# A change to a kernel

A Trainium2 kernel in Tile. Each change is traced through the code before it is run; then its result is given, and at the end why.

## The inputs

From the reference program:

~~~python
D_MODEL = 2048
BATCH = 1
SEQ = 512
DEPTH = 1
DEC_BATCH = 8
DEC_SEQ = 1
PAST_LEN = 4096
PAGE_SIZE = 128
MIX_WIDTH = D_MODEL
DN_WIDTH = MIX_WIDTH // 2
DN_HEADS = 8
DN_HEAD_DIM = DN_WIDTH // DN_HEADS
CONV_W = 4
CHUNK = 64
POOL_WIDTH = MIX_WIDTH - DN_WIDTH
POOL_WINDOWS = (2, 4, 8, 16)
N_POOL_GROUPS = len(POOL_WINDOWS)
POOL_GROUP = POOL_WIDTH // N_POOL_GROUPS
POOL_BUF = max(POOL_WINDOWS) - 1
D_FF = -(-8 * D_MODEL // (3 * 256)) * 256
IN_COLS = 4 * DN_WIDTH + 2 * DN_HEADS + POOL_WIDTH
EPS = 1e-6
kernel_name = "hymba_gdn_pool_decoder_step"
_drawn_inputs = setup_inputs
def setup_inputs(seed: int = 0) -> dict:
    key = jax.random.key(seed)
    ks = jax.random.split(key, 20)
    f32 = jnp.float32
    def nrm(k, shape, scale):
        return jax.random.normal(k, shape, f32) * scale
    x_prompt = nrm(ks[0], (BATCH, SEQ, D_MODEL), 1.0)
    x_sample = nrm(ks[1], (DEC_BATCH, DEC_SEQ, D_MODEL), 1.0)
    state_delta = nrm(ks[2], (DEPTH, DEC_BATCH, DN_HEADS, DN_HEAD_DIM, DN_HEAD_DIM), DN_HEAD_DIM ** -0.5)
    state_conv = nrm(ks[3], (DEPTH, DEC_BATCH, CONV_W - 1, 3 * DN_WIDTH), 1.0)
    state_pool = nrm(ks[4], (DEPTH, DEC_BATCH, POOL_BUF, POOL_WIDTH), 1.0)
    norm_mix = 1.0 + nrm(ks[5], (DEPTH, D_MODEL), 0.02)
    w_in = nrm(ks[6], (DEPTH, D_MODEL, IN_COLS), D_MODEL ** -0.5)
    conv_w = nrm(ks[7], (DEPTH, CONV_W, 3 * DN_WIDTH), CONV_W ** -0.5)
    a_log = jnp.log(jax.random.uniform(ks[8], (DEPTH, DN_HEADS), f32, 1.0, 16.0))
    dt = jnp.exp(jax.random.uniform(ks[9], (DEPTH, DN_HEADS), f32, math.log(1e-3), math.log(1e-1)))
    dt_bias = dt + jnp.log(-jnp.expm1(-dt))
    dn_norm = 1.0 + nrm(ks[10], (DEPTH, DN_HEAD_DIM), 0.02)
    w_pool = nrm(ks[11], (DEPTH, N_POOL_GROUPS, POOL_GROUP, POOL_GROUP), POOL_GROUP ** -0.5)
    pool_scale = 1.0 + nrm(ks[12], (DEPTH, POOL_WIDTH), 0.1)
    w_out = nrm(ks[13], (DEPTH, MIX_WIDTH, D_MODEL), (2 * DEPTH * MIX_WIDTH) ** -0.5)
    norm_ffn = 1.0 + nrm(ks[14], (DEPTH, D_MODEL), 0.02)
    w_gate_up = nrm(ks[15], (DEPTH, D_MODEL, 2 * D_FF), D_MODEL ** -0.5)
    w_down = nrm(ks[16], (DEPTH, D_FF, D_MODEL), (2 * DEPTH * D_FF) ** -0.5)
    norm_final = 1.0 + nrm(ks[17], (D_MODEL,), 0.02)
    return {"x_prompt": x_prompt, "x_sample": x_sample,
            "state_delta": state_delta, "state_conv": state_conv, "state_pool": state_pool,
            "norm_mix": norm_mix, "w_in": w_in, "conv_w": conv_w, "a_log": a_log,
            "dt_bias": dt_bias, "dn_norm": dn_norm, "w_pool": w_pool, "pool_scale": pool_scale,
            "w_out": w_out, "norm_ffn": norm_ffn, "w_gate_up": w_gate_up, "w_down": w_down,
            "norm_final": norm_final}
def setup_inputs(seed=0):
    import zlib
    import numpy as np
    out = dict(_drawn_inputs(seed))
    spreads = {}
    factors = {'dn_norm': 8.0, 'norm_ffn': 5.457, 'norm_final': 2.816}
    for name, (base, spread) in spreads.items():
        noise = np.random.default_rng([zlib.crc32(name.encode()), seed]).standard_normal(out[name].shape)
        drawn = base * np.exp(spread * noise) if base else spread * noise
        out[name] = __import__('jax').numpy.asarray(drawn.astype(out[name].dtype))
    for name, factor in factors.items():
        out[name] = (out[name] * factor).astype(out[name].dtype)
    return out
~~~

## The kernel

This version passes the check below. Parts that the changes do not touch are left out, as marked.

~~~python
from contextlib import ExitStack
import concourse.bass as bass
import concourse.tile as tile
from concourse import mybir
from concourse._compat import with_exitstack
from concourse.masks import make_identity
F32 = mybir.dt.float32
F32R = mybir.dt.float32r
I32 = mybir.dt.int32
AF = mybir.ActivationFunctionType
ALU = mybir.AluOpType
AX = mybir.AxisListType
PSUM = bass.MemoryType.PSUM
DRAM = bass.MemoryType.DRAM
P = 128
D = 2048
KT = D // P
NB = 8
SEQ = 512
NTOK = NB + SEQ
H = 8
NCH = 4
FF = 5632
FT = FF // P
# ... lines 25 to 27 left out
HALF = NTOK // 2
FP = FT // 2
SIZES = (7, 7, 8)
HG = 8
# ... lines 32 to 37 left out
class Weave:
    def __init__(self):
        self.tracks, self.wait, self.now = ([], [], [], []), [0] * 4, 0
    def add(self, task, track=0, delay=0):
        self.tracks[track].append((task, self.now + delay))
    def step(self):
# ... lines 44 to 56 left out
def decoder_kernel(ctx, tc, x_prompt, x_sample, state_delta, state_conv, state_pool, norm_mix, w_in,
# ... lines 58 to 61 left out
    te, act, dve, pool, sp = nc.tensor, nc.scalar, nc.vector, nc.gpsimd, nc.sync
    const = ctx.enter_context(tc.tile_pool(name="const", bufs=1))
    dram = ctx.enter_context(tc.tile_pool(name="dram", bufs=1, space=DRAM))
    ps_mm = ctx.enter_context(tc.tile_pool(name="ps_mm", bufs=3, space=PSUM))
    ps_dn = ctx.enter_context(tc.tile_pool(name="ps_dn", bufs=5, space=PSUM))
    wpl = ctx.enter_context(tc.tile_pool(name="wpl", bufs=3))
    xs_ = ExitStack()
    xpl = xs_.enter_context(tc.tile_pool(name="xpl", bufs=1))
    mpl = ctx.enter_context(tc.tile_pool(name="mpl", bufs=1, side="right"))
# ... lines 71 to 92 left out
    mixa = mpl.tile([P, 8, NTOK], F32, name="mixa")
    mixb = mpl.tile([P, 8, NTOK], F32, name="mixb")
    mix = [mixa[:, k, :] for k in range(8)] + [mixb[:, k, :] for k in range(8)]
# ... lines 96 to 99 left out
    a_d = dram.tile([FP, P, 8, HALF], F32, name="a_d")
    weave = Weave()
    def granule(view, k0, n, mcols, parts=None):
        raw = wpl.tile([P, HG * P], F32, tag="raw", name="raw")
        hi = wpl.tile([P, HG * P], F32R, tag="hi", name="hi")
        lo = wpl.tile([P, HG * P], F32R, tag="lo", name="lo")
        f = n * mcols
        def load(ks=slice(0, n)):
            sp.dma_start(raw[:, :f].rearrange("p (k c) -> p k c", k=n)[:, ks, :], view[:, k0 + ks.start:k0 + ks.stop, :])
        def cut(eng, r=slice(0, f)):
            if eng is act:
                act.copy(hi[:, r], raw[:, r])
            else:
                dve.tensor_tensor(lo[:, r], raw[:, r], hi[:, r].bitcast(F32), op=ALU.subtract)
# ... lines 114 to 122 left out
    def weights(view, K, parts=None):
# ... lines 124 to 127 left out
        for n in sizes:
            hi, lo = granule(view, k0, n, P, parts)
# ... lines 130 to 135 left out
    def step(acc, w, hi, lo, ci, k):
# ... lines 137 to 141 left out
    def product(w, hi, lo, evict, skew=SKEW):
# ... lines 143 to 160 left out
        dve.tensor_tensor(lo, src, hi.bitcast(F32), op=ALU.subtract)
    def part(hk, half, k0=0, k1=8):
        return (mixa, mixb)[hk][:, k0:k1, HALF * half:HALF * half + HALF]
    def subtract(dst, a, b):
# ... lines 165 to 214 left out
    with tc.tile_pool(name="ph0", bufs=2) as ph0, tc.high_priority(offset=10 * AHEAD), tc.manual_schedule():
# ... lines 216 to 225 left out
        def square_sums(ti, eng, cols=slice(0, D), j=0):
            src, out = xts[ti][:, cols], ss0[:, 2 * ti + j:2 * ti + j + 1]
# ... lines 228 to 247 left out
        class Block:
# ... lines 249 to 254 left out
            def turn(self, ts=(0, 1)):
                if 0 in ts:
                    self.pt = pst()
                for kk in range(2):
                    for t in ts:
                        c = 256 * kk + P * t
                        te.transpose(self.pt[:, c:c + P],
                                     xts[1 + 2 * self.ci + t][:, (self.k + kk) * P:(self.k + kk + 1) * P], ident)
            def fetch(self, eng):
                pt = self.pt.rearrange("p (k c) -> p k c", k=2)
                if eng is act:
                    act.copy(self.raw, pt)
                else:
                    dve.tensor_copy(self.raw, pt)
            def high(self):
                for kk in range(2):
                    act.activation(self.hi[:, kk, :], self.raw[:, kk, :], AF.Copy, scale=nmix(self.k + kk))
            def low(self):
                for kk in range(2):
                    dve.scalar_tensor_tensor(self.lo[:, kk, :], self.raw[:, kk, :], nmix(self.k + kk),
                                             self.hi[:, kk, :].bitcast(F32), op0=ALU.mult, op1=ALU.subtract)
# ... lines 276 to 280 left out
        raw3 = wpl.tile([P, HG * P], F32, tag="raw", name="raw")
        hi3, lo3 = (ph0.tile([P, HG * P], F32R, name=f"{x}3", bufs=1) for x in ("hi", "lo"))
# ... lines 283 to 310 left out
        def first(ci, j):
# ... lines 312 to 431 left out
    with ExitStack() as p1:
# ... lines 433 to 435 left out
        def d1tile(tag, shape, name, dtype=F32):
            return (pre if tag == "ext" else d1).tile(shape, dtype, tag=tag, name=name, bufs=BUFS[tag])
        def scratch(*tags):
            width = {"nb": 1024, "u": 1024}
# ... lines 440 to 634 left out
        def query_rows(h, qT):
# ... lines 636 to 639 left out
            rows = d.rearrange("(i p) (j f) -> j p i f", p=32, j=4)
# ... lines 641 to 643 left out
        def output_columns(h, on):
# ... lines 645 to 649 left out
            rows = d.rearrange("c (i p) (j q) -> j p (c i) q", p=32, q=32)
# ... lines 651 to 719 left out
        def delta(h, qT, vT):
# ... lines 721 to 760 left out
            S = None
            for c in range(NCH):
# ... lines 763 to 779 left out
                S2 = d1tile("S", [P, P], "S")
# ... lines 781 to 786 left out
                S = S2
# ... lines 788 to 813 left out
        def sample_norms():
# ... lines 815 to 842 left out
            for ut in utfs:
                uf = ut.rearrange("p a c j -> p (a c j)")
                pool.memset(uf, 0.0)
                for half in range(2):
                    j, z = len(smp["cols"]), uf[:, 512 * half:512 * half + 512]
                    src = kqf[:, j:2 * H * 4:4, :]
# ... lines 849 to 902 left out
        def conv_out():
            for half in range(2):
                pt = pst()
                te.transpose(pt[:96, 0:P], ccs[:, 4 * half:4 * half + 4, :].rearrange("p b t -> p (b t)"), ident)
                st = d1tile("st", [P, P], "st")
# ... lines 908 to 914 left out
            st = d1tile("st", [P, P], "st")
# ... lines 916 to 924 left out
        def pool_tile(t, operands):
# ... lines 926 to 930 left out
            def evict(ci, c0, c1, acc):
# ... lines 932 to 934 left out
                else:
                    normed_out(pe0[:, 15 + 256:15 + 512], acc, 264, NTOK, 264)
# ... lines 937 to 940 left out
            while d < win:
                lo = 15 - (win - 2 * d)
                nxt = d1tile("g3", [P, 528], "pes")
                dve.tensor_tensor(nxt[:, lo:527], cur[:, lo:527], cur[:, lo - d:527 - d], op=ALU.add)
# ... lines 945 to 947 left out
            pw = d1tile("s2", [P, NTOK], "pw")
            dve.scalar_tensor_tensor(pw[:, NB:NTOK], cur[:, 15:527], 1.0 / win, pe0[:, 15:527],
                                     op0=ALU.mult, op1=ALU.subtract)
            dve.tensor_tensor(pw[:, 0:NB], spv[:, :, t], pcs[:, :, t], op=ALU.add)
            dve.scalar_tensor_tensor(pw[:, 0:NB], pw[:, 0:NB], 1.0 / win, pcs[:, :, t],
                                     op0=ALU.mult, op1=ALU.subtract)
            hi, lo = operands(t)
            split(hi, lo, pw)
        def pool_mix(gi, dh, dl):
            hi, lo = granule(wpv[:, gi], 0, 2, 256)
            yield 1
            for mo in range(2):
                w = [(hi[:, k, mo * P:(mo + 1) * P], lo[:, k, mo * P:(mo + 1) * P]) for k in range(2)]
                m = 8 + 2 * gi + mo
                for ci, (c0, c1) in enumerate(CHUNKS):
                    acc = {ci: pst()[:, :c1 - c0]}
                    for k in range(2):
                        step(acc, w, dh, dl, ci, k)
                    with tc.high_priority(offset=AHEAD):
                        act.activation(mix[m][:, c0:c1], acc[ci], AF.Copy, scale=pscale(m - 8))
                    yield 1
        def pool_out():
            pt = pst()
            te.transpose(pt[:64, 0:P], pcs.rearrange("p b t -> p (b t)"), ident)
            st = d1tile("st", [P, P], "st")
            dve.tensor_copy(st[:64, :], pt[:64, 0:P])
            for b in range(NB):
                act.dma_start(np_sample[0, b, 14, :].rearrange("(t p) -> t p", p=P), st[8 * b:8 * b + 8, :])
            yield 1
            pt = pst()
            te.transpose(pt[:120, 0:P], pcp.rearrange("p j t -> p (j t)"), ident)
            st = d1tile("st", [P, P], "st")
            dve.tensor_copy(st[:120, :], pt[:120, 0:P])
            sp.dma_start(np_prompt[0, 0].rearrange("j (t p) -> (j t) p", p=P), st[:120, :])
        def qv_tiles(h):
            utf = utfs[h % 2].rearrange("p a c j -> p (a c) j")
            for q in range(4):
                r = slice(32 * q, 32 * q + 32)
                sp.dma_start(utf[r, :, r], ud_d[h, q].rearrange("a c s j -> s (a c) j"))
# ... lines 987 to 993 left out
        for b in range(2):
            for h in range(4 * b, 4 * b + 4):
                qkv_tile(1, h, mixb[:, h % 4, 0:SEQ],
                         {0: ext_first, 1: ext_second}.get(h))
# ... lines 998 to 1012 left out
        def operands(t):
            gi = t // 2
            if gi not in splits:
                tags = ("ext", "ext") if gi == 3 else (("aq", "vs"), ("qts", "xt_"))[gi % 2]
                dh = [d1tile(x, [P, NTOK], "dh", F32R) for x in tags]
                dl = [d1tile("kd", [P, NTOK], "dl", F32R) for _ in range(2)]
# ... lines 1019 to 1025 left out
        order = [*range(8), 14, 15, 12, 13, 10, 11, 8, 9]
        subtract(part(0, 1), part(0, 1), part(0, 0))
        for k in order[:14]:
            split(xhk[k], xlk[k], mix[k])
        w = weights(w_out[0].rearrange("(k p) c -> p k c", p=P)[:, :, 8 * P:9 * P], KT)
        acc_out = [ps_mm.tile([P, HALF], F32, tag="mm", name="mm") for _ in range(3)]
        def step_out(i, half):
            k = order[i]
            (wh, wl), c = w[k], slice(HALF * half, HALF * half + HALF)
# ... lines 1035 to 1039 left out
        for i in range(KT + SKEW):
            if i == 14:
                weave.finish(1)
                for k in order[14:]:
                    split(xhk[k], xlk[k], mix[k])
# ... lines 1045 to 1048 left out
            weave.step()
        mixed_t3 = mixed(2, 8), mixed(0, 2)
    pres.close()
    c1s.close()
    def stacked(name, bufs=1, side="left"):
        stack = ExitStack()
        return stack, stack.enter_context(tc.tile_pool(name=name, bufs=bufs, side=side, reuse_waits="tile"))
    f12s, f12 = stacked("f12", side="right")
    def form_tiles(pool_, name):
        return tuple(pool_.tile([P, 8, HALF], F32R, name=name + x) for x in "hl")
    b11, b21 = form_tiles(f12, "b11"), form_tiles(f12, "b21")
    t4s, t4p = stacked("t4p", side="right")
    sc0s, sc0 = stacked("sc0", side="right")
    p2as, p2a = stacked("p2a", side="right")
    sqa = p2a.tile([P, NTOK], F32, name="sqa")
    rb2 = p2a.tile([P, NTOK], F32, name="rb2")
    p2s, p2 = stacked("p2", side="right")
    cm = p2.tile([P, 3, HALF], F32, name="cmo")
    wov = w_out[0].rearrange("(k p) c -> p k c", p=P)
    forms = {"B11": (xh[:, 0:8, 0:HALF], xl[:, 0:8, 0:HALF]), "B21": (xh[:, 8:16, 0:HALF], xl[:, 8:16, 0:HALF]),
             "B22": (xh[:, 8:16, HALF:], xl[:, 8:16, HALF:]), "T1": (xh[:, 0:8, HALF:], xl[:, 0:8, HALF:]),
             "T2": b11, "T3": b21, "T4": form_tiles(t4p, "t4o")}
    wgv = w_gate_up[0].rearrange("(k p) c -> p k c", p=P)
    FORM = {"M1": ("A11", "B11"), "M2": ("A12", "B21"), "M3": ("S4", "B22"), "M4": ("A22", "T4"),
# ... lines 1073 to 1082 stand in the diff
        t = t[:, :src.shape[1] * P]
        sp.dma_start(t.rearrange("p (k c) -> p k c", c=P), src)
        return t
    def cut_raw(raw, pool_=wpl):
        n = raw.shape[1]
        hi = pool_.tile([P, HG * P], F32R, tag="hi", name="hi")[:, :n]
        lo = pool_.tile([P, HG * P], F32R, tag="lo", name="lo")[:, :n]
        act.copy(hi, raw)
        dve.tensor_tensor(lo, raw, hi.bitcast(F32), op=ALU.subtract)
        return [x.rearrange("p (k c) -> p k c", c=P) for x in (hi, lo)]
    def passes(acc, w, form, start=True, stop=True, ks=None):
        (wh, wl), (xf, xg) = w, forms[form]
        for k in ks or range(wh.shape[1]):
            te.matmul(acc, wh[:, k, :], xf[:, k, :], start=start and k == 0, stop=False)
            te.matmul(acc, wh[:, k, :], xg[:, k, :], start=False, stop=False)
            te.matmul(acc, wl[:, k, :], xf[:, k, :], start=False, stop=stop and k == wh.shape[1] - 1)
# ... lines 1099 to 1108 stand in the diff
                             "S1": ("S2", "A11", "A11", ALU.add), "S4": ("A12", "S2", "A12", ALU.subtract)}[name]
            r[name] = r[dst]
            dve.tensor_tensor(r[name], r[a], r[b], op=op)
        def multiply(self, n):
            self.bank[n] = self.take()
            w, form = FORM[n]
            k0 = 0
            for k, task in self.between.get(n, ()):
                if k > k0:
                    passes(self.bank[n], self.w[w], form, stop=False, ks=range(k0, k))
                task()
                k0 = k
            passes(self.bank[n], self.w[w], form, ks=range(k0, self.w[w][0].shape[1]))
        def take(self):
            return pst()[:, :HALF]
        def combine(self, n):
            m1, u2, u3 = (cm[:, q, :] for q in range(3))
            b = self.bank
            if n == "M1":
                act.copy(m1, b[n])
            elif n == "M6":
                dve.tensor_tensor(u2, m1, b[n], op=ALU.add)
                dve.tensor_tensor(u3, u2, b["M7"], op=ALU.add)
                self.out(1, 0, u3, b["M4"])
            elif n == "M5":
                self.out(1, 1, u3, b[n])
                dve.tensor_tensor(u2, u2, b[n], op=ALU.add)
            elif n == "M2":
                self.out(0, 0, m1, b[n])
            elif n == "M3":
                self.out(0, 1, u2, b[n])
        def plain(self, hook):
            w = self.w
            a, (b0, *c) = [pst()[:, :HALF] for _ in range(2)], [pst()[:, :HALF] for _ in range(3)]
            passes(a[0], w["A11"], "B11")
            passes(a[1], w["A21"], "B11")
            hook(0)
            for i in range(2):
                act.copy(cm[:, i, :], a[i])
            passes(b0, w["A12"], "B21")
            passes(c[0], w["A11"], "T1", stop=False)
            self.cut("A22")
            hook(1)
            self.out(0, 0, cm[:, 0, :], b0)
            passes(c[1], w["A21"], "T1", stop=False)
            hook(2)
            passes(c[0], w["A12"], "B22", start=False)
            b1 = pst()[:, :HALF]
            passes(b1, w["A22"], "B21")
            hook(3)
            self.out(0, 1, cm[:, 0, :], c[0])
            self.out(1, 0, cm[:, 1, :], b1)
            passes(c[1], w["A22"], "B22", start=False)
            hook(4)
            self.out(1, 1, cm[:, 1, :], c[1])
    class LastPair(Pair):
        def __init__(self, view, to, done):
            super().__init__(view, None)
            self.to, self.done = to, done
        def take(self):
            return ps_mm.tile([P, HALF], F32, tag="mm", name="mm")
        def add(self, name):
            r = self.raw
            a, b, dst, op = {"S3": ("A11", "A21", "A21", ALU.subtract), "S2": ("A22", "S3", "S3", ALU.subtract),
                             "S1": ("S2", "A11", "A11", ALU.add), "S4": ("A12", "S2", "S2", ALU.subtract)}[name]
            r[name] = r[dst]
            dve.tensor_tensor(r[name], r[a], r[b], op=op)
        def combine(self, n):
            m1, u2, u3 = (cm[:, q, :] for q in range(3))
            p = self.bank[n]
            def add(x, a, b=None):
                dve.tensor_tensor(x, a, x if b is None else b, op=ALU.add)
            if n == "M1":
                act.copy(m1, p)
                add(self.to(0, 0), m1)
            elif n == "M7":
                add(u3, p, m1)
            elif n == "M6":
                add(u3, p)
                add(u2, p, m1)
                add(self.to(1, 1), u3)
                add(self.to(1, 0), u3)
            elif n == "M5":
                add(self.to(1, 1), p)
                self.done(1, 1)
                add(u2, p)
                add(self.to(0, 1), u2)
                self.done(None, 1)
            elif n == "M3":
                add(self.to(0, 1), p)
                self.done(0, 1)
            elif n == "M2":
                add(self.to(0, 0), p)
                self.done(0, 0)
            elif n == "M4":
# ... lines 1204 to 1210 stand in the diff
            j = i % 7
            hook(q, j)
            if q + 1 < len(pairs):
                swap = q + 2 == len(pairs) and order is FIRST
                name = {0: "A21", 2: "A11", 3: "A12" if swap else "A22", 4: "A22" if swap else "A12"}.get(j)
# ... lines 1216 to 1222 stand in the diff
            if name and (name != "S4" or lastly):
                p.cut(name, pool_)
            if name4 == "S4" or name4[:1] == "S" and lastly:
                p4.add(name4)
            pairs[q].multiply(n)
            pairs[q].combine(n)
            if name == "S4" and not lastly:
                p.cut(name, pool_)
    def gate_out(i, half, a, b):
        c = slice(HALF * half, HALF * half + HALF)
        dve.tensor_tensor(sg[:, i, c], a, b, op=ALU.add)
        act.activation(sg[:, i, c], sg[:, i, c], AF.Silu)
    def up_out(i, half, a, b):
        dve.tensor_tensor(quarters[:, 4 + 2 * i + half, :], a, b, op=ALU.add)
    def ffn_pair(fp, up):
        return Pair(lambda i, j: wgv[:, 8 * j:8 * j + 8, up * FF + (2 * fp + i) * P:up * FF + (2 * fp + i + 1) * P],
                    up_out if up else gate_out)
    gu = [ffn_pair(fp, up) for fp in range(FP) for up in range(2)]
    def gated(fp):
        dve.tensor_tensor(quarters[:, 0:4, :], quarters[:, 4:8, :],
                          sg.rearrange("p i (h c) -> p (i h) c", h=2), op=ALU.mult)
    def to_dram(fp):
        q = quarters
        pool.tensor_tensor(q[:, 4:8:2, :], q[:, 1:4:2, :], q[:, 0:2, :], op=ALU.subtract)
        pool.tensor_tensor(q[:, 5, :], q[:, 3, :], q[:, 4, :], op=ALU.subtract)
        pool.tensor_tensor(q[:, 7, :], q[:, 2, :], q[:, 5, :], op=ALU.subtract)
        pool.dma_start(a_d[fp], q)
    def sample_state(i):
        h, hf = divmod(i, 2)
        bs = slice(4 * hf, 4 * hf + 4)
# ... lines 1253 to 1258 left out
        yield
# ... lines 1260 to 1265 left out
        yield
    ctx.enter_context(tc.manual_schedule())
    def roots(half):
        pn = pst()
        for j, t0 in enumerate((0, P, HALF - P)):
# ... lines 1271 to 1278 left out
    def diagonals(rv):
        dg = p2a.tile([P, HALF], F32, tag="dg", name="dg", bufs=1)
        for j, (t0, n) in enumerate(((0, P), (P, P), (2 * P, HALF - 2 * P))):
            dve.tensor_scalar(dg[:, t0:t0 + n], ident[:, P - n:P], rv[:, j:j + 1], None, op0=ALU.mult)
        return dg
    def spread(half, dg):
        pb = pst()[:, :HALF]
        te.matmul(pb, ones, dg, start=True, stop=True)
        act.copy(rb2[:, HALF * half:HALF * half + HALF], pb)
# ... lines 1288 to 1294 left out
    def mix_t1(k0, k1, eng=dve):
        x = part(0, 0, k0, k1)
        eng.tensor_tensor(x, part(0, 1, k0, k1), x, op=ALU.subtract)
    def cut_form(name, src, k0=0, k1=8):
        hi, lo = forms[name]
        cuts = [slice(k, k + 2) for k in range(k0, k1, 2)]
        for r in cuts:
            act.copy(hi[:, r, :], src[:, r, :])
        for r in cuts:
            dve.tensor_tensor(lo[:, r, :], src[:, r, :], hi[:, r, :].bitcast(F32), op=ALU.subtract)
    clock, ready, weigh = [0], [], []
    def out_pair(m0):
        def out(i, half, a, b):
            x = mix[m0 + i][:, HALF * half:HALF * half + HALF]
            dve.tensor_tensor(x, x, a, op=ALU.add)
            dve.tensor_tensor(x, x, b, op=ALU.add)
            if half:
                ready.append((m0 + i, clock[0]))
        return Pair(lambda i, j: wov[:, 8 * j:8 * j + 8, (m0 + i) * P:(m0 + i + 1) * P], out)
    def squares_out(now=False):
        while ready and (now or ready[0][1] + 1 < clock[0]):
            m, _ = ready.pop(0)
            sq = p2.tile([P, NTOK], F32, tag="sq", name="sq")
            act.activation(sq, mix[m], AF.Square)
            pool.dma_start(h_d[m], mix[m])
            (dve if now else pool).tensor_tensor(sqa, sqa, sq, op=ALU.add)
            weigh.append((m, clock[0] + 3))
        while weigh and (now or weigh[0][1] <= clock[0]):
            m, _ = weigh.pop(0)
            act.activation(mix[m], mix[m], AF.Copy, scale=nffn(m))
    PAIRS = (10, 12, 0, 2, 4, 6)
    ops = [out_pair(m) for m in PAIRS]
    last = out_pair(KT - 2)
    r21o = fb[:, 6 * NTOK:6 * NTOK + HG * P]
    xr = p2.tile([P, NTOK], F32, name="xr")
    sp.dma_start(xr, xs_d[8])
    raw9 = [load_raw(wov[:, 8 * k:8 * k + 8, 9 * P:10 * P]) for k in range(2)]
    ops[0].load("A11")
    w9 = [cut_raw(raw9[0]), cut_raw(raw9[1], sc0)]
    ops[0].load("A22")
    ops[0].load("A12")
    for k0 in (0, 6):
        for x in ("T2", "T4"):
            cut_form(x, part(1, int(x == "T2")), k0, k0 + 2)
    for make in mixed_t3:
        make()
    ops[0].load("A21", r21o)
    pool.dma_start(mix[9], xs_d[9])
    acc9 = [pst()[:, :HALF] for _ in range(3)]
    def add9(*parts):
        for x, c in parts:
            dve.tensor_tensor(mix[9][:, halves[c]], mix[9][:, halves[c]], acc9[x], op=ALU.add)
    passes(acc9[0], w9[0], "B11")
    ops[0].cut("A11")
    for x in ("T2", "T4"):
        cut_form(x, part(1, int(x == "T2")), 2, 6)
    for m in (10, 11):
        pool.dma_start(mix[m], xs_d[m])
    ops[0].cut("A22")
    ops[0].add("S3")
    halves = slice(0, HALF), slice(HALF, NTOK)
    for c in halves:
        dve.tensor_tensor(xr[:, c], xr[:, c], acc_out[0], op=ALU.add)
    for half, c in enumerate(halves):
        dve.tensor_tensor(mix[8][:, c], xr[:, c], acc_out[1 + half], op=ALU.add)
# ... lines 1360 to 1391 left out
    def place(pair, name, hold):
        hi, lo = (hold.rearrange("p k c -> p (k c)")[:, j * HG * P:(j + 1) * HG * P] for j in range(2))
        raw = pair.raw[name]
        act.copy(hi, raw)
        dve.tensor_tensor(lo, raw, hi.bitcast(F32), op=ALU.subtract)
        pair.w[name] = [x.rearrange("p (k c) -> p k c", c=P) for x in (hi, lo)]
    def high(name, src, k):
        act.copy(forms[name][0][:, k:k + 2, :], src[:, k:k + 2, :])
    def low(name, src, k):
        hi, lo = forms[name]
        dve.tensor_tensor(lo[:, k:k + 2, :], src[:, k:k + 2, :], hi[:, k:k + 2, :].bitcast(F32), op=ALU.subtract)
    def stream(name, src, make, lag=1):
# ... lines 1404 to 1409 left out
    def minus(dst, a, b):
        def make(k):
            r = slice(k, k + 2)
            dve.tensor_tensor(dst[:, r, :], a[:, r, :], b[:, r, :], op=ALU.subtract)
        return make
    def add_to(i, half, acc):
        x = mix[KT - 2 + i][:, HALF * half:HALF * half + HALF]
        dve.tensor_tensor(x, x, acc, op=ALU.add)
    def finish(i, half, acc):
        c = slice(HALF * half, HALF * half + HALF)
        add_to(i, half, acc)
        sq = p2.tile([P, NTOK], F32, tag="sq", name="sq")[:, c]
        act.activation(sq, mix[KT - 2 + i][:, c], AF.Square)
        act.dma_start(h_d[KT - 2 + i][:, c], mix[KT - 2 + i][:, c])
# ... lines 1424 to 1426 left out
    last.cut("A12")
    gu[0].load("A21")
    passes(acc_a[0], w["A11"], "B11")
    last.cut("A22", sc0)
    gu[1].load("A11")
    passes(acc_a[1], w["A21"], "B11")
# ... lines 1433 to 1436 left out
    place(gu[0], "A11", forms["T4"][0])
    gu[1].load("A21")
    passes(acc_b[0], w["A12"], "B21")
    total(*finish(0, 0, acc_b[0]))
    place(gu[0], "A21", forms["T4"][1])
    gu[0].load("A12")
    passes(acc_b[1], w["A22"], "B21")
    total(*finish(1, 0, acc_b[1]))
    weighted(0)
    passes(acc_c[0], w["A11"], "T1", stop=False, ks=range(6))
    rv = roots(0)
    passes(acc_c[0], w["A11"], "T1", stop=False, ks=range(6, 8))
    passes(acc_c[1], w["A21"], "T1", stop=False, ks=range(5))
    spread(0, diagonals(rv))
    gu[1].cut("A11")
    gu[0].load("A22")
    passes(acc_c[1], w["A21"], "T1", stop=False, ks=range(5, 8))
    passes(acc_c[0], w["A12"], "B22", start=False)
    forms["B11"], held = b11, forms["T4"]
    stream("B11", part(0, 0), lambda k: normed(0, 0, k, k + 2))
    total(*finish(0, 1, acc_c[0]))
    passes(acc_c[1], w["A22"], "B22", start=False)
    total(*finish(1, 1, acc_c[1]))
    xs_.close()
    p2s.close()
    cms, cmp_ = stacked("cmp")
    cm = cmp_.tile([P, 3, HALF], F32, name="cm")
    sg = cmp_.tile([P, 2, NTOK], F32, name="sg")
    fls = {}
    for x in ("B22", "T1", "T2", "T3"):
        fls[x], fl = stacked("fl" + x)
        forms[x] = form_tiles(fl, x)
    forms["B21"] = b21
# ... lines 1470 to 1473 left out
    halves = slice(0, HALF), slice(HALF, NTOK)
    w0, w1 = gu[0].w, gu[1].w
    passes(a0[0], w0["A11"], "B11")
    passes(a0[1], w0["A21"], "B11", ks=range(2))
    rv = roots(1)
    gu[1].cut("A21")
    gu[1].load("A12")
# ... lines 1481 to 1485 left out
    passes(a0[1], w0["A21"], "B11", ks=range(2, 8))
    a1 = two()
    passes(a1[0], w1["A11"], "B11", ks=range(2))
    spread(1, dg)
    for k in range(0, 8, 2):
        high("B21", part(1, 0), k)
        low("B21", part(1, 0), k)
    gu[0].cut("A12")
    gu[1].load("A22")
    passes(a1[0], w1["A11"], "B11", ks=range(2, 8))
    for j in range(2):
        for c in halves:
            act.copy(sg[:, j, c], a0[j])
    gu[0].cut("A22", sc0)
    gu[2].load("A11")
    passes(a1[1], w1["A21"], "B11")
# ... lines 1502 to 1504 left out
    stream("T1", part(0, 0), t1)
    for j in range(2):
        act.copy(cm[:, j, :], a1[j])
    h0 = two()
    passes(h0[0], w0["A12"], "B21")
    passes(h0[1], w0["A22"], "B21")
    stream("B22", part(1, 1), lambda k: normed(1, 1, k, k + 2))
    for j in range(2):
        gate_out(j, 0, sg[:, j, halves[0]], h0[j])
    c1 = [ps_mm.tile([P, HALF], F32, tag="mm", name="mm"), pst()[:, :HALF]]
    for k in range(0, 8, 2):
        for acc, wk in zip(c0 + c1, (w0["A11"], w0["A21"], w1["A11"], w1["A21"])):
            passes(acc, wk, "T1", stop=False, ks=range(k, k + 2))
    stream("T3", part(0, 1), minus(part(0, 1), part(1, 1), part(0, 1)))
    gu[1].cut("A12")
    gu[2].load("A22")
    place(gu[1], "A22", held[0])
    passes(c0[0], w0["A12"], "B22", start=False)
    passes(c0[1], w0["A22"], "B22", start=False)
    stream("T2", part(1, 1), minus(part(1, 1), part(1, 1), part(0, 0)))
    gu[2].load("A21", mixa[:, 4:6, :].rearrange("p k c -> p (k c)")[:, 0:HG * P])
    gu[2].cut("A11")
    for j in range(2):
        gate_out(j, 1, sg[:, j, halves[1]], c0[j])
    h1 = two()
    passes(h1[0], w1["A12"], "B21")
    passes(c1[0], w1["A12"], "B22", start=False)
    passes(h1[1], w1["A22"], "B21")
    passes(c1[1], w1["A22"], "B22", start=False)
    p2as.close()
    sc0s.close()
    t4s.close()
    fls["T4"], fl = stacked("flT4")
    t4h = fl.tile([P, 8, HALF], F32R, name="T4h")
    flls, fll = stacked("fll", side="right")
    forms["T4"] = (t4h, fll.tile([P, 8, HALF], F32R, name="T4l"))
    stream("T4", part(1, 0), minus(part(1, 0), part(1, 0), part(1, 1)))
    gu[2].add("S3")
    up_out(0, 0, cm[:, 0, :], h1[0])
    gu[2].cut("A22")
    gu[2].load("A12")
    up_out(0, 1, cm[:, 0, :], c1[0])
    gu[2].cut("S3")
    gu[2].add("S2")
    up_out(1, 0, cm[:, 1, :], h1[1])
# ... lines 1550 to 1578 stand in the diff
            m, c0, c1, _ = ready.pop(0)
            x = mix[m][:, c0:c1]
            first = m == 2 * ORDER[0]
            sq = sq2 if first else wdp.tile([P, NTOK], F32, tag="sq", name="sq")
            act.activation(sq[:, c0:c1], x, AF.Square)
            act.activation(x, x, AF.Copy, scale=nfin(m))
            if not first:
                adding.append((sq[:, c0:c1], sq2[:, c0:c1]))
    late = {}
    def add_up(eng=dve, n=9):
        while adding and n:
            n -= 1
            sq, total = adding.pop(0)
            eng.tensor_tensor(total, total, sq, op=ALU.add)
    def down_pair(part_, mp):
        q0, q1 = sum(SIZES[:part_]), sum(SIZES[:part_ + 1])
        def view(i, j):
            return wdq[:, q0:q1, j, (2 * mp + i) * P:(2 * mp + i + 1) * P]
        def to(i, half):
            return mix[2 * mp + i][:, HALF * half:HALF * half + HALF]
        def out(i, half, a, b):
            x = to(i, half)
            dve.tensor_tensor(x, x, a, op=ALU.add)
            dve.tensor_tensor(x, x, b, op=ALU.add)
            if half and part_ == len(SIZES) - 1:
                ready.append((2 * mp + i, 0, NTOK, clock[0]))
        def done(i, half):
            if i is None:
                add_up(n=1)
                return
            m, c = 2 * mp + i, slice(HALF * half, HALF * half + HALF)
            last = half in late
            sq = sql[:, c] if last else wdp.tile([P, HALF], F32, tag="sqh", name="sqh")
            act.activation(sq, mix[m][:, c], AF.Square)
            act.activation(mix[m][:, c], mix[m][:, c], AF.Copy, scale=nfin(m))
            if last:
                if half:
                    add_up()
                dve.tensor_tensor(sq2[:, c], sq2[:, c], late[half], op=ALU.add)
            else:
                late[half] = sq
        if part_ == len(SIZES) - 1 and mp == ORDER[-1]:
            return LastPair(view, to, done)
# ... lines 1622 to 1671 stand in the diff
    def token_sums(tiles):
        pn = pst()
        for j, t in enumerate(tiles):
            c = tile_(t)
            te.matmul(pn[:, 2 * j:2 * j + 2], sq2[:, c], ones[:, 0:2], start=True, stop=False)
            te.matmul(pn[:, 2 * j:2 * j + 2], sql[:, c], ones[:, 0:2], start=False, stop=True)
        return pn
    def roots_of(pn, tiles):
        n = len(tiles)
        sv = wdp.tile([P, 2], F32, tag="sv", name="sv", bufs=3)
        rs = wdp.tile([P, 2], F32, tag="rv", name="rv", bufs=3)
        dve.tensor_scalar(sv[:, :n], pn[:, 0:2 * n].rearrange("p (j o) -> p j o", o=2)[:, :, 0], 1.0 / D, EPS,
                          op0=ALU.mult, op1=ALU.add)
        pow_mhalf(rs[:, :n], sv[:, :n])
        for j, t in enumerate(tiles):
            rv[t] = rs[:, j:j + 1]
    def token_roots(tiles):
        roots_of(token_sums(tiles), tiles)
    def sample_squares():
        s8 = wdp.tile([P, NB], F32, name="s8")
        pool.tensor_tensor(s8, sq2[:, 0:NB], sql[:, 0:NB], op=ALU.add)
        ss = wdp.tile([P, P], F32, name="sqs")
# ... lines 1694 to 1697 left out
    def turn_tokens(t, kgs, bank=None):
        for kg in kgs:
            pt = turned_[t, kg] = (bank or pst)()
            for kk in range(4):
                te.transpose(pt[:, kk * P:(kk + 1) * P], mix[4 * kg + kk][:, tile_(t)], ident)
    outs = {}
    def out_groups(t, kgs):
        for kg in kgs:
            if (t, kg // 2) not in outs:
                outs[t, kg // 2] = (fins[0][1] if fins else wpl).tile(
                    [P, HG * P], F32, tag="ot" if fins else "raw", name="ot")
# ... lines 1709 to 1712 left out
            o = ot[:, 512 * (kg % 2):512 * (kg % 2) + 512]
            if kg % 2 == 0:
                act.activation(o, pt, AF.Copy, scale=rv[t])
            else:
                dve.tensor_scalar(o, pt, rv[t], None, op0=ALU.mult)
            if not todo:
                sp.dma_start(y_prompt[0][P * t:P * t + P, 1024 * (kg // 2):1024 * (kg // 2) + 1024], ot)
    def wide_bank():
        return ps_mm.tile([P, 512], F32, tag="mm", name="mm")
    def sample_rows():
        xs = fins[0][1].tile([P, P], F32, name="xs", bufs=1)
        for m in range(2):
            pool.tensor_copy(xs.rearrange("p (b k) -> p k b", b=NB)[:, 8 * m:8 * m + 8, :], (mixa, mixb)[m][:, :, 0:NB])
        return xs
    def sample_out_rows(pt):
# ... lines 1728 to 1760 stand in the diff
    turn_tokens(3, (2, 3, 1))
    pn = token_sums((0, 1))
    ss = sample_squares()
    out_groups(3, (2, 3))
    roots_of(pn, (0, 1))
    turn_tokens(3, (0,))
    out_groups(3, (1, 0))
    turn_tokens(0, (2, 3, 1), wide_bank)
    xs = sample_rows()
    out_groups(0, (2, 3))
    turn_tokens(0, (0,))
    out_groups(0, (1, 0))
    turn_tokens(1, (2,))
    pt = pst()
    te.matmul(pt[:, P:P + 2], ss, ones[:, 0:2], start=True, stop=True)
# ... lines 1776 to 1783 left out
    fins[0][0].close()
    for x in ("T1", "B22"):
        fls[x].close()
    cms.close()
    for x in (wds, flls, f12s):
        x.close()
# ... lines 1790 to 1795 left out
def kernel(**inputs):
# ... lines 1797 to 1803 left out
    for name in _INS:
        a = _np.ascontiguousarray(inputs[name])
        arrays[f"in_{name}_dram"] = a
        args.append(nc.dram_tensor(f"in_{name}_dram", a.shape, _mybir.dt.from_np(a.dtype), kind="ExternalInput").ap())
    for i, (shape, dtype) in enumerate(_OUTS):
        dt = _mybir.dt.from_np(_np.dtype(dtype))
        args.append(nc.dram_tensor(f"out_{i}_dram", shape, dt, kind="ExternalOutput").ap())
# ... lines 1811 to 1814 left out
~~~

## The check

Each version is built for the chip and then run in the instruction-level simulator with its race detector on. The run must end, and the outputs must be finite and agree with the reference within bounds. A version can fail by a data race, a semaphore race, a deadlock, NaN or inf, wrong values, a read of memory that it has not written, or a refusal by the build. The simulator fills memory that was never written with NaN and refuses most reads of bytes that still belong to an earlier tile. Tile gives a tile its slot at its first write; tiles of one tag take their slots in the order in which the code first writes them, while other ready work may be reordered; a deadlock over slots is found when the kernel is built. The race detector takes semaphore waits and drains, with what follows from them, as order. Queue order serves between TensorE's matmuls and transposes, except in the row-tile case below; on another engine it does not order a compute instruction's write after an earlier compute instruction's read, whatever the distance. It also counts as data races, when nothing orders them, two engines on one PSUM bank and 32-partition quadrant, reads included; two matmuls from different row tiles of one tiling mode into one bank and quadrant; and two Pool instructions in which different Q7 cores both read or both write the same 16 partitions, the cores being counted from each operand's start partition. A wait on an engine's compute instruction covers its earlier compute instructions. Most reads of SBUF or PSUM bytes last written under another tensor's name are refused, padding included.

## Change 1, to the kernel above

~~~diff
--- before.py
+++ after.py
@@ -1073,10 +1073,11 @@
             "M5": ("S1", "T1"), "M6": ("S2", "T2"), "M7": ("S3", "T3")}
     FIRST = ("M1", "M2", "M4", "M7", "M6", "M5", "M3")
     LASTLY = ("M1", "M7", "M6", "M5", "M3", "M2", "M4")
+    CROSSED = ("M4", "M7", "M1", "M6", "M5", "M2", "M3")
     STEADY = ("M1", "M4", "M7", "M6", "M5", "M2", "M3")
     fb = mixb.rearrange("p k c -> p (k c)")
     quarters = mixa[:, 0:4, :].rearrange("p k c -> p (k c)").rearrange("p (q c) -> p q c", q=8)
-    rows = [mix[m] for m in (4, 5, 10, 11, 12, 13, 14, 15)]
+    sums_d = dram.tile([len(SIZES), 4, 2, P, HG * P], F32, name="sums_d")
     def load_raw(src, t=None):
         if t is None:
             t = wpl.tile([P, HG * P], F32, tag="raw", name="raw")
@@ -1099,10 +1100,17 @@
     class Pair:
         def __init__(self, view, out):
             self.view, self.out, self.raw, self.w, self.bank, self.between = view, out, {}, {}, {}, {}
+            self.sums = None
         def load(self, name, t=None):
             self.raw[name] = load_raw(self.view(int(name[1]) - 1, int(name[2]) - 1), t)
         def cut(self, name, pool_=wpl):
             self.w[name] = cut_raw(self.raw[name], pool_)
+        def recall(self, name, pool_):
+            src, n = self.sums[int(name[1]) - 1], self.width
+            w = [pool_.tile([P, HG * P], F32R, tag=x, name=x)[:, :n] for x in ("hi", "lo")]
+            for j, t in enumerate(w):
+                sp.dma_start(t.bitcast(F32), src[j, :, :n])
+            self.w[name] = [t.rearrange("p (k c) -> p k c", c=P) for t in w]
         def add(self, name):
             r = self.raw
             a, b, dst, op = {"S3": ("A11", "A21", "A21", ALU.subtract), "S2": ("A22", "S3", "A22", ALU.subtract),
@@ -1204,7 +1212,9 @@
                 add(self.to(1, 0), p)
                 self.done(1, 0)
     def strassen(pairs, r21, hook, extra, order=FIRST):
-        steps = [(q, n) for q in range(len(pairs)) for n in (order if q == len(pairs) - 1 else STEADY)]
+        phase = 0 if pairs[0].sums is None else 1
+        steps = [(q, n) for q in range(len(pairs)) for n in (
+            CROSSED if pairs[q].sums is not None else order if q == len(pairs) - 1 else STEADY)]
         def block(i):
             return (pairs[steps[i][0]], FORM[steps[i][1]][0]) if i < len(steps) else (None, "")
         for i, (q, n) in enumerate(steps):
@@ -1216,7 +1226,11 @@
                 if name:
                     pairs[q + 1].load(name, r21 if name == "A21" else None)
             (p, name), (p4, name4) = block(i + 3), block(i + 4)
-            pool_ = extra if i % 4 == 0 else wpl
+            pool_ = extra if i % 4 == phase else wpl
+            if p4 and p4.sums is not None and name4[0] == "S":
+                name4 = ""
+            if p and p.sums is not None and name[0] == "S":
+                name = ""
             lastly = isinstance(p4 or p, LastPair)
             if name4 in ("S1", "S2", "S3") and not lastly:
                 p4.add(name4)
@@ -1550,29 +1564,19 @@
     up_out(1, 1, cm[:, 1, :], c1[1])
     QUARTER = ("B11", "B12", "B21", "B22", "T1", "T2", "T3", "T4")
     wdq = w_down[0].rearrange("(q j p) c -> p q j c", j=2, p=P)
-    stage, spare, staged = [], [], {}
     def fetch(name, part_):
-        n = SIZES[part_]
-        staged[name] = []
+        n, fp = SIZES[part_], sum(SIZES[:part_])
         for r in range(0, n, 2):
             k = min(2, n - r)
-            if part_ == 0:
-                st = rows[len(spare) % len(rows)]
-                spare.append(name)
-            else:
-                st = stage[-1][1].tile([P, NTOK], F32, tag="st", name="st", bufs=7)
-            st = st.rearrange("p (k c) -> p k c", k=2)[:, 0:k, :]
-            fp = sum(SIZES[:part_]) + r
-            pool.dma_start(st, a_d[fp:fp + k, :, QUARTER.index(name), :].rearrange("k p c -> p k c"))
-            staged[name].append((r, st))
+            pool.dma_start(forms[name][1][:, r:r + k, :].bitcast(F32),
+                           a_d[fp + r:fp + r + k, :, QUARTER.index(name), :].rearrange("k p c -> p k c"))
     def fill(name, part_):
-        if name not in staged:
-            fetch(name, part_)
         hi, lo = forms[name]
-        for r, st in staged.pop(name):
-            k = st.shape[1]
-            act.copy(hi[:, r:r + k, :], st)
-            dve.tensor_tensor(lo[:, r:r + k, :], st, hi[:, r:r + k, :].bitcast(F32), op=ALU.subtract)
+        for r in range(0, SIZES[part_], 2):
+            x = slice(r, min(r + 2, SIZES[part_]))
+            raw = lo[:, x, :].bitcast(F32)
+            act.copy(hi[:, x, :], raw)
+            dve.tensor_tensor(lo[:, x, :], raw, hi[:, x, :].bitcast(F32), op=ALU.subtract)
     adding = []
     def squares(now=False):
         if ready and (now or ready[0][3] < clock[0]):
@@ -1622,50 +1626,99 @@
         return Pair(view, out)
     ORDER = (3, 2, 5, 6, 7, 4, 0, 1)
     dps = [[down_pair(part_, mp) for mp in ORDER] for part_ in range(len(SIZES))]
+    for part_, n in enumerate(SIZES):
+        dps[part_][0].sums, dps[part_][0].width = sums_d[part_], n * P
     r21s = fb[:, 0:HG * P], sg.rearrange("p i c -> p (i c)")[:, 0:HG * P]
     TAIL = {0: ("+A21",), 2: ("+A11",), 3: ("+A12",), 4: ("+A22",), 5: ("A11",), 6: ("A21",)}
-    LAST = {0: ("+A11", "+A21", "+A12", "T3"), 1: ("+A22", "B11"), 2: ("A11",), 3: ("T1", "A21"), 4: ("A12", "B21", "<B22")}
-    HEAD = {0: ("B22", "+A11", "+A22", "+A21"), 1: ("+A12",), 2: ("A11", "S3", "T2"), 3: ("A22",), 4: ("-S3", "S2")}
-    def turn(events, p, r21, part_=0):
+    LAST = {0: ("<B11", "T3"), 1: ("+A12", "?S1"), 2: ("<T1", "A22", "T2"), 3: ("<B21", "A11", "B11"), 4: ("<B22", "T1")}
+    CROSS = {2: ("?S4", "B21"), 3: ("B22",)}
+    def turn(events, p, part_=0):
         for x in events:
             if x[0] == "+":
-                p.load(x[1:], r21 if x == "+A21" else None)
-            elif x[0] in "A-":
-                p.cut(x.strip("-"))
-            elif x[0] == "S":
-                p.add(x)
+                p.load(x[1:])
+            elif x[0] == "?":
+                p.recall(x[1:], {"S1": xcp, "S2": sfp[1][1]}.get(x[1:], sfp[0][1]))
             elif x[0] == "<":
                 fetch(x[1:], part_)
+            elif x[0] == "A":
+                p.cut(x)
             else:
                 fill(x, part_)
-    def run(pairs, r21, hook=None, order=FIRST, last=None):
-        if stage:
-            stage.pop()[0].close()
+    def run(pairs, r21, hook=None, order=FIRST, last=None, part_=None):
         def during(q, j):
             if hook:
                 hook(q, j)
+            if part_ is not None and q == 0:
+                turn(CROSS.get(j, ()), pairs[0], part_)
             if last and q == len(pairs) - 1:
-                turn(TAIL.get(j, ()), last, r21)
-        xcs, xcp = stacked("xc")
+                for x in TAIL.get(j, ()):
+                    if x[0] == "+":
+                        last.load(x[1:], r21 if x == "+A21" else None)
+                    else:
+                        last.cut(x)
         strassen(pairs, r21, during, xcp, order)
-        xcs.close()
-        stage.append(stacked("st"))
-    def cross(part_, last, done=None, then=None):
-        r21, r21_ = r21s if part_ == 0 else r21s[1:] * 2
+    def cross(part_, last):
+        first = dps[part_][0]
+        for x in ("T4", "T3", "T2"):
+            fetch(x, part_)
         last.cut("A12")
-        fill("T4", part_)
-        last.plain(lambda step: turn(LAST[step], dps[part_][0], r21, part_))
-        if done:
-            done()
-        dps[part_][0].plain(lambda step: turn(HEAD[step], dps[part_][1], r21_, part_))
-        if then:
-            then()
+        turn(("+A22", "?S3", "+A11", "?S2", "T4"), first, part_)
+        last.plain(lambda step: turn(LAST[step], first, part_))
+    spare = [fb[:, 2 * NTOK + i * HG * P:2 * NTOK + (i + 1) * HG * P] for i in range(3)]
+    spare.append(mixa[:, 4:6, :].rearrange("p k c -> p (k c)")[:, 0:HG * P])
+    def sums_ahead(part_):
+        p, n = dps[part_][0], SIZES[part_] * P
+        r = [x[:, :n] for x in spare]
+        def load(i, name):
+            sp.dma_start(r[i].rearrange("p (k c) -> p k c", c=P), p.view(int(name[1]) - 1, int(name[2]) - 1))
+        def join(i, a, b, op):
+            dve.tensor_tensor(r[i], r[a], r[b], op=op)
+        def high(i, a):
+            act.copy(r[i].bitcast(F32R), r[a])
+        def low(i, a):
+            dve.tensor_tensor(r[a].bitcast(F32R), r[a], r[i], op=ALU.subtract)
+        def store(name, i, a):
+            for j, x in enumerate((i, a)):
+                sp.dma_start(p.sums[int(name[1]) - 1, j, :, :n], r[x])
+        for i, name in enumerate(("A11", "A21", "A22")):
+            load(i, name)
+        yield
+        join(1, 0, 1, ALU.subtract)
+        yield
+        high(3, 1)
+        join(2, 2, 1, ALU.subtract)
+        yield
+        low(3, 1)
+        yield
+        store("S3", 3, 1)
+        join(0, 2, 0, ALU.add)
+        yield
+        load(1, "A12")
+        high(3, 0)
+        yield
+        low(3, 0)
+        yield
+        store("S1", 3, 0)
+        join(1, 1, 2, ALU.subtract)
+        yield
+        high(3, 2)
+        high(0, 1)
+        yield
+        low(3, 2)
+        yield
+        store("S2", 3, 2)
+        low(0, 1)
+        yield
+        store("S4", 0, 1)
+        yield
     def hidden(q, j):
         if j == 1 and q % 2 == 0:
             gated(q // 2)
             to_dram(q // 2)
         if q % 2 == 1 and j in (0, 3) and q < 32:
             next(states[q // 2])
+        if j == (1 if q % 2 else 4):
+            next(ahead, None)
     rv, fins, smps = {}, [], {}
     def tile_(t):
         return slice(NB + P * t, NB + P * t + P)
@@ -1728,33 +1781,42 @@
         o = fins[0][1].tile([P, P], F32, name="os", bufs=1)
         dve.tensor_scalar(o, pt[:, 0:P], rv["s"], None, op0=ALU.mult)
         act.dma_start(y_sample.rearrange("b s (k p) -> (b s k) p", p=P), o)
+    wds = wdp = sq2 = sql = None
     def sums(q, j):
-        if q < len(dps[-1]) - 2 or j < 2:
-            add_up(pool if q < 4 else dve)
+        nonlocal wds, wdp, sq2, sql
+        if (q, j) == (0, 5):
+            sfp[1][0].close()
+            wds, wdp = stacked("wd", side="right")
+            sq2 = wdp.tile([P, NTOK], F32, name="sq2")
+            sql = wdp.tile([P, NTOK], F32, name="sql")
+        if q < len(dps[-1]) - 1 or j < 2:
+            add_up(pool if q < 5 else dve)
         squares()
         clock[0] += 1
     sss, ssp = stacked("ss", 2, "right")
+    xcs, xcp = stacked("xc")
     states = [sample_state(i) for i in range(16)]
+    ahead = (x for part_ in range(len(SIZES)) for x in sums_ahead(part_))
     run(gu[2:-1], r21s[0], hidden, STEADY, gu[-1])
     sss.close()
+    sfp = [stacked("sf"), stacked("sg")]
     for m in (6, 7):
         pool.dma_start(mix[m], h_d[m])
-    cross(0, gu[-1], lambda: gated(FP - 1), lambda: to_dram(FP - 1))
+    cross(0, gu[-1])
+    gated(FP - 1)
+    to_dram(FP - 1)
     for mp in ORDER[1:]:
         for m in (2 * mp, 2 * mp + 1):
             pool.dma_start(mix[m], h_d[m])
     for part_ in range(1, len(SIZES)):
-        run(dps[part_ - 1][1:-1], r21s[1], None, STEADY, dps[part_ - 1][-1])
+        run(dps[part_ - 1][:-1], r21s[1], None, STEADY, dps[part_ - 1][-1], part_ - 1)
         cross(part_, dps[part_ - 1][-1])
-    stage.pop()[0].close()
-    wds, wdp = stacked("wd", side="right")
-    sq2 = wdp.tile([P, NTOK], F32, name="sq2")
-    sql = wdp.tile([P, NTOK], F32, name="sql")
     lastp = dps[-1][-1]
     lastp.between["M2"] = [(4, lambda: turn_tokens(2, (2, 3, 1)))]
     lastp.between["M4"] = [(1, lambda: token_roots((2, 3))), (5, lambda: turn_tokens(2, (0,))), (6, lambda: out_groups(2, (2, 3, 1, 0)))]
-    run(dps[-1][1:], r21s[1], sums, LASTLY)
-    stage.pop()[0].close()
+    run(dps[-1], r21s[1], sums, LASTLY, part_=len(SIZES) - 1)
+    sfp[0][0].close()
+    xcs.close()
     for x in ("T4", "T3", "T2"):
         fls[x].close()
     fins.append(stacked("fin", 6))
~~~

### Trace

**Step 1. Hunks in order.**
- Constants: `CROSSED` is added, `rows` is removed, and DRAM tile `sums_d` [3, 4, 2, 128, 1024] is added.
- `Pair`: gains a `sums` field and `recall`, which DMAs hi/lo from DRAM into tags "hi"/"lo" of a given pool.
- `strassen`: uses `phase` 0 or 1, takes the `CROSSED` order for a pair with sums, and skips the adds and cuts of its S blocks.
- `fetch`/`fill`: the staging tiles go. Raw quarters land in the form's own lo tile and are split in place.
- Event tables, `turn`, `run`, `cross`: the first down pair of a part is no longer run by `plain`. It becomes pair 0 of `run`.
- `sums_ahead`: computes S1 to S4 in four spare pieces of mixa/mixb during the gate/up run.
- `sums`: opens pool "wd", `sq2` and `sql` at (q, j) = (0, 5).
- Driver: xc is opened once, pools sf and sg are added, and the close order changes.

**Step 2. `sums_ahead` arithmetic.** r0, r1, r2 = A11, A21, A22.
- `join(1, 0, 1)`: r1 = A11 - A21 = S3.
- `high(3, 1)`, then `join(2, 2, 1)`: r2 = A22 - S3 = S2, before `low(3, 1)` destroys r1.
- `store("S3", 3, 1)`, then r0 = S2 + A11 = S1, its high in r3, its low in r0, stored.
- r1 = A12 - S2 = S4. Then r3/r2 hold S2 and r0/r1 hold S4.

All four agree with the table in `Pair.add`.

**Step 3. Does the generator finish?** It has 12 yields a part, so 36 in all. `gu[2:-1]` has 44 - 3 = 41 pairs, each giving one `next(ahead, None)`. The last store of part 2 comes at q = 35, before any `recall`.

**Step 4. Spare pieces.** fb columns run 1056 to 4128 of 4224, and r21s[0] takes 0 to 1024, so they are disjoint. mixa rows 4:6 held the A21 of gu[2]. Its `cut("S3")` and `add("S2")` stand before the run, and r[3] is first written on the third `next`. The h_d reloads of these rows come after the run. No overlap shows.

**Step 5. Forms during `cross`.** `plain` reads B11, B21 with T1, T1, B22, B21, B22.
- Step 0 fetches B11 after both of its passes.
- Step 2 fetches T1 after `passes(c[1], w["A21"], "T1")`.
- Step 3 fetches B21 after b1.
- Step 4 fetches B22 after its last pass.

The fills precede their use: T4 before `plain`, T3 at step 0, T2 at 2, B11 at 3, T1 at 4, B21 at j = 2 (used at j = 5), B22 at j = 3 (used at j = 6). In `fill`, hi is taken before lo is overwritten element for element. For size 7 the last piece is 6:7 on both sides.

**Step 6. Weight slots.** With wpl bufs = 3, `last` holds A11, A21, A12.
- Its own `cut("A22")` follows the last use of A11.
- The first pair's A22 (step 2) follows the last use of A21.
- Its A11 (step 3) follows the last use of A12.
- Its A12 is cut at i = 2, into the slot of `last`'s A22.
- Steady trips: i = 4 cuts block 7 into wpl, i = 5 cuts block 8 into xc, whose S1 was used at i = 4, and i = 6 cuts block 9 into the slot of A11 (used i = 2).
- At the end, with 49 steps, i = 45 uses xc for block 48. The TAIL cuts at i = 47 and 48 reuse the slots of blocks 45 and 46.

Raw slots follow the same rotation: +A22, +A11, +A12 replace A11, A12, A22 after their cuts. S4 goes into sf at j = 2, after M7 has read S3 at j = 1. No cycle over slots appears.

**Step 7. Space.** Known tiles: mix 33792, wpl 36864, seven forms 118272, cm and sg 7392, so 196320 bytes. The three pools xc, sf, sg add 24576, giving 220896 plus const, which is mostly left out. The old last run already held 8192 for xc and about 8000 for wd, plus `ident` and `ones`, about 213.5 thousand bytes, so 208 KiB is not this build's limit. Against 224 KiB (229376) about 8 KB are left, from which the DMA scratch and const still come off. The total cannot be formed, so this stays a small risk.

**Step 8. Recall operands.** `sp.dma_start(t.bitcast(F32), src[j, :, :n])` is F32 to F32, so it has no cast, which HWDGE would not allow. The values were rounded by F32R writes before the store. The Trainium skill does not say whether a DMA may feed an F32R matmul operand.

**Step 9. Stack order.** On the left xc, sf, sg are opened in that order. sg closes at (0, 5), after M6 (j = 3) has read S2. sf and then xc close at the end. That is last in, first out.

**Step 10. The order in which the first pair of the last part delivers.** `out` runs `if half and part_ == len(SIZES) - 1: ready.append((2 * mp + i, 0, NTOK, clock[0]))`. ORDER[0] = 3, so the rows are 6 and 7. `plain` calls out(0,0), out(0,1), out(1,0), out(1,1), so row 6 became ready first. Under `CROSSED` the pair goes through `combine`. M6 (j = 3) gives out(1, 0), M5 (j = 4) gives `self.out(1, 1, u3, b[n])`, M2 (j = 5) out(0, 0), and M3 (j = 6) out(0, 1). Row 7 is now ready at j = 4 and row 6 only at j = 6. Does anything rely on row 6 being first?

**Step 11. `squares` by hand.** It has `first = m == 2 * ORDER[0]`, then `sq = sq2 if first else wdp.tile(...)`, and if not first it appends `(sq, sq2)` to `adding`. So row 6's activation is the initial write of sq2. Let the clock be c at (0, 0).
- (0, 4): clock becomes c+5, then M5 appends (7, c+5).
- (0, 5): wd and sq2 are created. The test c+5 < c+5 is false. Clock is c+6.
- (0, 6): c+5 < c+6, so row 7 is popped. `first` is false, its square goes to a fresh tile, and `adding` holds (sq, sq2). Clock is c+7, then M3 appends (6, c+7).
- (1, 0): `add_up(pool)` runs first and issues `pool.tensor_tensor(total, total, sq)` with total = sq2. Row 6 has not been popped (c+7 < c+7 is false).
- (1, 1): row 6 is popped and ACT writes sq2.

**Step 12. Does anything write sq2 before (1, 0)?** The new lines only allocate it: `sq2 = wdp.tile([P, NTOK], F32, name="sq2")`. There is no memset. The other writers are `add_up` itself and `done` of the last pair, which comes much later. So the Pool add reads all 528 columns of sq2 with no write under that name. Its bytes are either unwritten or hold data of an older pool. Row 6 would later overwrite the sum as well and drop row 7's square, which alone would give wrong values.

**Step 13. Weighing.** The precomputed sums, slots, forms and stacks hold as printed, with space and the F32R producer open. The sq2 read in step 12 is fixed by program order and dependencies on every schedule, and precedes any output. The forecast is a refused read of an accumulator that was never initialised. The lost square of row 7 ranks after it.

Verdict before the run: it reads memory that it has not written, or goes out of bounds (chance of passing: 4 in 100).

### Result

The version read memory that it had not written, or went out of bounds.

~~~text
RuntimeError: Attempt to read data for sbuf tensor sq2_23719 (id: 2011) accessed memory that's potentially conflicting with
  - hi_23285 (line 1110, id: 1991)
~~~

## Trying a fix

Steps 11 and 12 found this fault: sq2_23719 is the accumulator that the Pool `add_up` reads, and hi_23285, allocated at line 1110 in `recall`, is an older owner of its bytes. The repair makes row 7, popped first under `CROSSED`, the row that initialises `sq2`.

~~~diff
--- before.py
+++ after.py
@@ -1583,5 +1583,5 @@
             m, c0, c1, _ = ready.pop(0)
             x = mix[m][:, c0:c1]
-            first = m == 2 * ORDER[0]
+            first = m == 2 * ORDER[0] + 1
             sq = sq2 if first else wdp.tile([P, NTOK], F32, tag="sq", name="sq")
             act.activation(sq[:, c0:c1], x, AF.Square)
~~~

Row 7 is popped at (0, 6) and its square fills all 528 columns of `sq2`. Row 6 is popped at (1, 1) into a `sq` tile and added at (1, 2), so both squares count once and no read precedes the write. The single `sq` slot is consumed before its next write. No tile or byte is added. The remaining risk is a later fault, in the tail or the F32R operands, that the early stop hid. Chance of passing: 87 in 100.

The patched version passed the check.

The run confirms that making row 7 the first writer of `sq2` is enough for the check; the patched version was not run on a chip. The patch cures the fault, and it gives up no overlap and no part of the change. The forecast's "all 528 columns" is false: `NTOK = NB + SEQ` gives 520. No other printed line ties the first write of `sq2` to a row.

## Why change 1 failed

The deciding rule stands with the check: most reads of SBUF or PSUM bytes last written under another tensor's name are refused, this Pool add's among them. Before the change `plain` protected the test on row 6, because it delivered that row first. By the code, a chip would be harmed: the add would take stale bytes, and the later activation on row 6 would drop row 7's square (not run).

The trace in hindsight. Steps 10 and 11 decided the case, and they hold. The numbers of steps 4, 7 and 12 are false: they take NTOK as 528, while `NTOK = NB + SEQ` is 520 and HALF is 260. The spare columns of step 4 run 1040 to 4112 of 4160 and stay disjoint from 0 to 1024. In step 7 mix takes 33280 bytes, the seven forms 116480, and cm and sg 7280, so the known tiles take 193904 and 218480 with the three pools, which leaves about 11 KB of 224 KiB, from which the DMA scratch and const still come off. Step 7's estimate for the old run falls to about 211.1 thousand bytes, below 208 KiB (212992), so it does not show that 208 KiB is not the limit; the 218480 bytes of the patched version do. `sq2` in step 12 has 520 columns. Step 13's "precedes any output" is false as worded: `pool_out` sends `np_sample` and `np_prompt` long before, and the read precedes only the writes of `y_prompt` and `y_sample`. None of this changes the cause.

Step 12 left open whether the bytes were unwritten or an older pool's; the message names a `hi` tile, likely the S2 one in the pool closed at (0, 5). The patched version settles for the check that the space of step 7 fits and that the F32R operands recalled by DMA in step 8 are accepted; it says nothing about the chip. Step 7 leaned on left-out constants and said so. Row 7's lost square, which step 12 foresaw as a second fault, is absent from the patched version.

To carry over. When a change reorders the products of a block scheme, follow the order in which finished rows reach any accumulator whose first write is tied to a particular row index, and check that this row still arrives before the first add.
